# First full hand-synchronised kernel: conformer conv layer, multiscale pool layer, two conv FFNs, with split-float32r matmuls

A Trainium2 kernel in raw Bass, reviewed for correctness before it was run.

## The reference

~~~python
import jax, jax.numpy as jnp
from jax import lax
import numpy as np
D_MODEL = 1024
BATCH = 1
SEQ = 512
DEPTH = 2
N_MIXERS = 2
N_A_LAYERS = (DEPTH + 1) // 2
N_B_LAYERS = DEPTH // 2
CONV_KERNEL = 31
POOL_WINDOWS = (2, 4, 8, 16)
N_POOL_GROUPS = len(POOL_WINDOWS)
POOL_GROUP_DIM = D_MODEL // N_POOL_GROUPS
D_FF = ((8 * D_MODEL // 3 + 127) // 128) * 128
FFN_CONV_KERNEL = 3
RMS_EPS = 1e-6
LN_EPS = 1e-5
kernel_name = "hybrid_conformerconv_msnpool_convffn"
def rmsnorm(x, g):
    xf = x.astype(jnp.float32)
    y = xf * lax.rsqrt(jnp.mean(xf * xf, axis=-1, keepdims=True) + RMS_EPS)
    return (y * g.astype(jnp.float32)).astype(x.dtype)
def layernorm(x, g, b):
    xf = x.astype(jnp.float32)
    mu = jnp.mean(xf, axis=-1, keepdims=True)
    var = jnp.mean(jnp.square(xf - mu), axis=-1, keepdims=True)
    y = (xf - mu) * lax.rsqrt(var + LN_EPS)
    return (y * g.astype(jnp.float32) + b.astype(jnp.float32)).astype(x.dtype)
def causal_dwconv(x, w, b):
    k, c = w.shape
    y = lax.conv_general_dilated(
        x, w[:, None, :].astype(x.dtype),
        window_strides=(1,), padding=((k - 1, 0),),
        dimension_numbers=("NWC", "WIO", "NWC"),
        feature_group_count=c)
    return y + b
def conformer_conv_module(h, w_pw1, b_pw1, w_dw, b_dw, ln_g, ln_b, w_pw2, b_pw2):
    d = h.shape[-1]
    a = jnp.einsum("bsd,de->bse", h, w_pw1) + b_pw1
    u = a[..., :d] * jax.nn.sigmoid(a[..., d:])
    u = causal_dwconv(u, w_dw, b_dw)
    u = jax.nn.silu(layernorm(u, ln_g, ln_b))
    return jnp.einsum("bsd,de->bse", u, w_pw2) + b_pw2
def multiscale_pool_mixer(h, w_grp, b_grp, scale):
    bsz, s, d = h.shape
    hf = h.astype(jnp.float32)
    cs = jnp.concatenate(
        [jnp.zeros((bsz, 1, d), jnp.float32), lax.cumsum(hf, axis=1)], axis=1)
    t = jnp.arange(s)
    outs = []
    for g, w in enumerate(POOL_WINDOWS):
        sl = slice(g * POOL_GROUP_DIM, (g + 1) * POOL_GROUP_DIM)
        c = cs[..., sl]
        lagged = jnp.pad(c[:, : s + 1 - w], ((0, 0), (w - 1, 0), (0, 0)))
        win_sum = c[:, 1:] - lagged
        cnt = jnp.minimum(t + 1, w).astype(jnp.float32)[None, :, None]
        outs.append(win_sum / cnt - hf[..., sl])
    pooled = jnp.stack(outs, axis=2).astype(h.dtype)
    mixed = jnp.einsum("bsgc,gce->bsge", pooled, w_grp).reshape(bsz, s, d)
    return scale * (mixed + b_grp)
def conv_ffn(h, w_up, w_dw, b_dw, w_down):
    up = jnp.einsum("bsd,df->bsf", h, w_up)
    act, gate = up[..., :D_FF], up[..., D_FF:]
    act = causal_dwconv(act, w_dw, b_dw)
    return jnp.einsum("bsf,fd->bsd", jax.nn.silu(act) * gate, w_down)
def setup_inputs(seed: int = 0) -> dict:
    key = jax.random.key(seed)
    ks = jax.random.split(key, 24)
    f32 = jnp.float32
    D, G, Cg = D_MODEL, N_POOL_GROUPS, POOL_GROUP_DIM
    nrm = lambda k, shape, sc: jax.random.normal(k, shape, f32) * sc
    gain = lambda k, shape: 1.0 + 0.05 * jax.random.normal(k, shape, f32)
    return {
        "x": jax.random.normal(ks[0], (BATCH, SEQ, D), f32),
        "norm_mix": gain(ks[1], (DEPTH, D)),
        "norm_ffn": gain(ks[2], (DEPTH, D)),
        "conv_w_pw1": nrm(ks[3], (N_A_LAYERS, D, 2 * D), D ** -0.5),
        "conv_b_pw1": nrm(ks[4], (N_A_LAYERS, 2 * D), 0.02),
        "conv_w_dw": nrm(ks[5], (N_A_LAYERS, CONV_KERNEL, D), CONV_KERNEL ** -0.5),
        "conv_b_dw": nrm(ks[6], (N_A_LAYERS, D), 0.02),
        "conv_ln_g": gain(ks[7], (N_A_LAYERS, D)),
        "conv_ln_b": nrm(ks[8], (N_A_LAYERS, D), 0.02),
        "conv_w_pw2": nrm(ks[9], (N_A_LAYERS, D, D), D ** -0.5),
        "conv_b_pw2": nrm(ks[10], (N_A_LAYERS, D), 0.02),
        "pool_w": nrm(ks[11], (N_B_LAYERS, G, Cg, Cg), Cg ** -0.5),
        "pool_b": nrm(ks[12], (N_B_LAYERS, D), 0.02),
        "pool_scale": gain(ks[13], (N_B_LAYERS, D)),
        "ffn_w_up": nrm(ks[14], (DEPTH, D, 2 * D_FF), D ** -0.5),
        "ffn_w_dw": nrm(ks[15], (DEPTH, FFN_CONV_KERNEL, D_FF), FFN_CONV_KERNEL ** -0.5),
        "ffn_b_dw": nrm(ks[16], (DEPTH, D_FF), 0.02),
        "ffn_w_down": nrm(ks[17], (DEPTH, D_FF, D), D_FF ** -0.5),
        "final_norm": gain(ks[18], (D,)),
    }
def reference(x, norm_mix, norm_ffn, conv_w_pw1, conv_b_pw1, conv_w_dw, conv_b_dw,
              conv_ln_g, conv_ln_b, conv_w_pw2, conv_b_pw2, pool_w, pool_b, pool_scale,
              ffn_w_up, ffn_w_dw, ffn_b_dw, ffn_w_down, final_norm):
    ia, ib = 0, 0
    for i in range(DEPTH):
        h = rmsnorm(x, norm_mix[i])
        if i % N_MIXERS == 0:
            x = x + conformer_conv_module(
                h, conv_w_pw1[ia], conv_b_pw1[ia], conv_w_dw[ia], conv_b_dw[ia],
                conv_ln_g[ia], conv_ln_b[ia], conv_w_pw2[ia], conv_b_pw2[ia])
            ia += 1
        else:
            x = x + multiscale_pool_mixer(h, pool_w[ib], pool_b[ib], pool_scale[ib])
            ib += 1
        h = rmsnorm(x, norm_ffn[i])
        x = x + conv_ffn(h, ffn_w_up[i], ffn_w_dw[i], ffn_b_dw[i], ffn_w_down[i])
    return rmsnorm(x, final_norm)
_drawn_inputs = setup_inputs
def setup_inputs(seed=0):
    import zlib
    import numpy as np
    out = dict(_drawn_inputs(seed))
    spreads = {}
    factors = {'conv_b_pw1': 4.253,
     'conv_ln_b': 5.035,
     'conv_b_pw2': 3.193,
     'pool_b': 4.289,
     'ffn_b_dw': 4.644}
    for name, (base, spread) in spreads.items():
        noise = np.random.default_rng([zlib.crc32(name.encode()), seed]).standard_normal(out[name].shape)
        drawn = base * np.exp(spread * noise) if base else spread * noise
        out[name] = __import__('jax').numpy.asarray(drawn.astype(out[name].dtype))
    for name, factor in factors.items():
        out[name] = (out[name] * factor).astype(out[name].dtype)
    return out
~~~

## The kernel

A first version; none has passed the check yet.

The kernel runs the whole two-layer network on one core with channels on partitions and time on the free axis. Each float32 operand of the projections and the diagonal matmuls is split into a rounded float32r part and a remainder, and three matmul passes recover near-float32 products. In PW1 and UP, RMS scaling is applied after the projections, so matmuls can start before the statistics are ready. The depthwise convolution is shared between diagonal matmuls on TensorE and multiply-adds on VectorE, and weights stream through two slots ordered by counting semaphores.

~~~python
import concourse.bass as bass
from concourse import mybir
from contextlib import ExitStack
P = 128
D = 1024
T = 512
FF = 2816
KD = D // P
KF = FF // P
UNIT = 8 * 2 * P
DOWN_K = KF // 2
DOWN_UNIT = DOWN_K * P
POOL_UNIT = 2 * 2 * 2 * P
TAPS = 31
PAD = TAPS - 1
WINDOWS = (2, 4, 8, 16)
RMS_EPS = 1e-6
LN_EPS = 1e-5
DEPTH = 2
PW1_STEPS = 4
PW2_STEPS = 2
UP_STEPS = KF // 2
DOWN_STEPS = KD
M_PW1 = 0
M_PW2 = M_PW1 + PW1_STEPS
M_UP = [M_PW2 + PW2_STEPS, 0]
M_DOWN = [M_UP[0] + UP_STEPS, 0]
M_POOL = M_DOWN[0] + DOWN_STEPS
M_UP[1] = M_POOL + 1
M_DOWN[1] = M_UP[1] + UP_STEPS
DRAINED_PW1, DRAINED_UP, DRAINED_POOL = 0, (PW1_STEPS, PW1_STEPS + UP_STEPS + 2), PW1_STEPS + UP_STEPS
X_PW2, X_DOWN, X_POOL = 0, (KD, 3 * KD), 2 * KD
H_IN, H_PW2, H_POOL = 0, KD, 2 * KD
Q_IN, Q_PW2, Q_DOWN, Q_POOL = 0, KD, (2 * KD, 4 * KD), 3 * KD
S_IN, S_PW2, S_DOWN, S_POOL = 0, KD + 1, (2 * (KD + 1), 4 * (KD + 1)), 3 * (KD + 1)
COL = {}
_at = 0
for _name, _n in [("mix0", KD), ("mix1", KD), ("ffn0", KD), ("ffn1", KD), ("final", KD), ("b_pw1", 2 * KD),
                  ("b_dw", KD), ("ln_g", KD), ("ln_b", KD), ("b_pw2", KD), ("pool_b", KD), ("pool_s", KD),
                  ("w_dw", KD * TAPS), ("ffn_dw", DEPTH * KF * 4)]:
    COL[_name] = _at
    _at += _n
N_COLS = _at
PE_TAPS = [12, 12, 12, 15]
MAX_PE_TAPS = max(PE_TAPS)
BANK_SUM, BANK_CONV, BANK_MEAN = 4, 5, 7
def build(nc, x_in, vecs, ident_in, w_pw1, w_pw2, w_up, w_down, w_pool, out):
    f32, f32r = mybir.dt.float32, mybir.dt.float32r
    ALU, ACT = mybir.AluOpType, mybir.ActivationFunctionType
    MUL, ADD, SUB = ALU.mult, ALU.add, ALU.subtract
    ctx = ExitStack()
    with ctx:
        at = [nc.sbuf_base]
        def place(name, shape, dt, offset=None):
            size = 4
            for n in shape[1:]:
                size *= n
            size = (size + 31) // 32 * 32
            if offset is None:
                offset = at[0]
                at[0] += size
            return nc.alloc_sbuf_tensor_at(name, shape, dt, offset=offset)
        at[0] = (at[0] + 31) // 32 * 32
        par = place("par", [P, N_COLS], f32)
        ident = place("ident", [P, P], f32)
        ones = place("ones", [P, P], f32)
        eps = place("eps", [P, 2], f32)
        inv_count = place("inv_count", [P, 16], f32)
        x_res = place("x_res", [P, KD, T], f32)
        h_hi = place("h_hi", [P, KD, T], f32r)
        h_lo = place("h_lo", [P, KD, T], f32r)
        w_raw = [place(f"w_raw{s}", [P, UNIT], f32) for s in range(2)]
        w_hi = [place(f"w_hi{s}", [P, UNIT], f32r) for s in range(2)]
        w_lo = [place(f"w_lo{s}", [P, UNIT], f32r) for s in range(2)]
        rms = place("rms", [P, T], f32)
        sumsq = place("sumsq", [P, T], f32)
        sq = place("sq", [P, 2, T], f32)
        act_in = place("act_in", [P, 2, 2 + T], f32)
        y = place("y", [P, 2, T], f32)
        U_HI = at[0]
        u_hi = place("u_hi", [P, KF, T], f32r)
        U_LO = at[0]
        u_lo = place("u_lo", [P, KF, T], f32r)
        v_hi, v_lo = u_lo[:, 0:KD, :], u_lo[:, KD:2 * KD, :]
        conv_out = place("conv_out", [P, KD, T], f32, U_HI)
        o = U_HI + KD * T * 4
        glu = place("glu", [P, 2, PAD + T], f32, o)
        glu_hi = place("glu_hi", [P, 2, PAD + T], f32r, o + 4352)
        glu_lo = place("glu_lo", [P, 2, PAD + T], f32r, o + 2 * 4352)
        tap_sum = place("tap_sum", [P, 2, T], f32, o + 3 * 4352)
        val = place("val", [P, 2, T], f32, o + 3 * 4352 + 4096)
        gate = place("gate", [P, 2, T], f32, o + 3 * 4352 + 2 * 4096)
        tap_hi = place("tap_hi", [P, KD * TAPS], f32r, U_LO)
        tap_lo = place("tap_lo", [P, KD * TAPS], f32r, U_LO + 1024)
        diag_hi = [place(f"diag_hi{t}", [P, MAX_PE_TAPS, P], f32r, U_LO + 2048 + t * MAX_PE_TAPS * 512) for t in range(2)]
        diag_lo = [place(f"diag_lo{t}", [P, MAX_PE_TAPS, P], f32r, U_LO + 2048 + (2 + t) * MAX_PE_TAPS * 512) for t in range(2)]
        mean = place("mean", [P, T], f32, o)
        rstd = place("rstd", [P, T], f32, o + 2048)
        pool_h = place("pool_h", [P, 2, 16 + T], f32, U_HI)
        win_a = place("win_a", [P, 2, 16 + T], f32, U_HI + 4224)
        win_b = place("win_b", [P, 2, 16 + T], f32, U_HI + 2 * 4224)
        pooled = place("pooled", [P, 2, T], f32, U_HI + 3 * 4224)
        out_sb = place("out_sb", [P, KD, T], f32, U_HI)
        bank = [ctx.enter_context(nc.psum_tensor(f"bank{b}", [P, T], f32)) for b in range(8)]
        def sem(name):
            return ctx.enter_context(nc.semaphore(name))
        def sems(name, n=2):
            return [sem(f"{name}{i}") for i in range(n)]
        par_loaded, ident_loaded, out_stored = sem("par_loaded"), sem("ident_loaded"), sem("out_stored")
        x_loaded = sems("x_loaded", 4)
        raw_loaded = sems("raw_loaded")
        w_rounded = sems("w_rounded")
        w_split = sems("w_split")
        unit_done = sems("unit_done")
        drained = sems("drained", 4)
        x_updated, h_rounded, h_split = sem("x_updated"), sem("h_rounded"), sem("h_split")
        squared, summed = sem("squared"), sem("summed")
        stat_mm, root_done, rms_ready = sem("stat_mm"), sem("root_done"), sem("rms_ready")
        consts_set, memory_cleared = sem("consts_set"), sem("memory_cleared")
        taps_split, tap_rounded = sem("taps_split"), sem("tap_rounded")
        diag_ready = sems("diag_ready")
        gate_ready, glu_done = sems("gate_ready"), sems("glu_done")
        glu_rounded, glu_split = sems("glu_rounded"), sems("glu_split")
        tap_step = sems("tap_step")
        conv_mm, conv_drained = sems("conv_mm"), sem("conv_drained")
        mean_mm, mean_ready, centred = sem("mean_mm"), sem("mean_ready"), sem("centred")
        dev_squared, dev_summed = sem("dev_squared"), sem("dev_summed")
        std_ready, rstd_ready = sem("std_ready"), sem("rstd_ready")
        normed, swished, v_rounded, v_split = sem("normed"), sem("swished"), sem("v_rounded"), sem("v_split")
        tap2_done, tap1_done, conv3_done = sems("tap2_done"), sems("tap1_done"), sems("conv3_done")
        silu_done, act_scaled = sems("silu_done"), sems("act_scaled")
        u_rounded, u_split = sems("u_rounded"), sems("u_split")
        pool_step, pooled_done = sem("pool_step"), sem("pooled_done")
        out_ready = sem("out_ready")
        def col(name, i, n=1):
            return par[:, bass.ds(COL[name] + i, n)]
        def flat(ap):
            return ap.rearrange("p a t -> p (a t)")
        def chunk(tensor, c):
            return flat(tensor[:, bass.ds(c, 1), :])
        def as_f32(ap):
            return ap.bitcast(f32)
        block = ctx.enter_context(nc.Block())
        @block.sync
        def _(sp):
            sp.dma_start(par[:, :], vecs).then_inc(par_loaded, 16)
            sp.dma_start(x_res[:, 0:2, :], x_in[:, 0:2, :]).then_inc(x_loaded[0], 16)
            def load_step(source, first, m, columns, wait=True):
                for s in range(2):
                    if wait:
                        sp.wait_ge(w_split[s], m)
                    sp.dma_start(w_raw[s][:, 0:columns], source[first + s]).then_inc(raw_loaded[s], 16)
            load_step(w_pw1, 0, M_PW1, UNIT, wait=False)
            for q in range(1, 4):
                sp.dma_start(x_res[:, 2 * q:2 * q + 2, :], x_in[:, 2 * q:2 * q + 2, :]).then_inc(x_loaded[q], 16)
            sp.dma_start(ident[:, :], ident_in).then_inc(ident_loaded, 16)
            with sp.Fori(1, PW1_STEPS) as i:
                load_step(w_pw1, 2 * i, M_PW1 + i, UNIT)
            with sp.Fori(0, PW2_STEPS) as i:
                load_step(w_pw2, 2 * i, M_PW2 + i, UNIT)
            for layer in range(DEPTH):
                if layer == 1:
                    load_step(w_pool, 0, M_POOL, POOL_UNIT)
                with sp.Fori(0, UP_STEPS) as i:
                    load_step(w_up, 2 * i + 2 * UP_STEPS * layer, M_UP[layer] + i, UNIT)
                with sp.Fori(0, DOWN_STEPS) as e:
                    load_step(w_down, 2 * e + 2 * DOWN_STEPS * layer, M_DOWN[layer] + e, DOWN_UNIT)
            for c in range(KD):
                sp.wait_ge(out_ready, c + 1)
                sp.dma_start(out[:, c, :], out_sb[:, c, :]).then_inc(out_stored, 16)
            sp.wait_ge(out_stored, 16 * KD)
        @block.gpsimd
        def _(pool):
            nc.gpsimd.memset(ones[:, :], 1.0).then_inc(consts_set, 1)
            nc.gpsimd.memset(eps[:, 0:1], RMS_EPS).then_inc(consts_set, 1)
            nc.gpsimd.memset(eps[:, 1:2], LN_EPS).then_inc(consts_set, 1)
            nc.gpsimd.memset(act_in[:, :, 0:2], 0.0).then_inc(consts_set, 1)
            nc.gpsimd.memset(glu[:, :, 0:PAD], 0.0).then_inc(consts_set, 1)
            for t in range(max(WINDOWS) - 1):
                nc.gpsimd.memset(inv_count[:, t:t + 1], 1.0 / (t + 1)).then_inc(consts_set, 1)
        CONSTS = 5 + max(WINDOWS) - 1
        @block.scalar
        def _(act):
            def round_unit(s, m, columns, first=False):
                act.wait_ge(raw_loaded[s], 16 * (m + 1))
                if not first:
                    act.wait_ge(unit_done[s], m)
                nc.scalar.activation(w_hi[s][:, 0:columns], w_raw[s][:, 0:columns], ACT.Copy).then_inc(w_rounded[s], 1)
            def round_x(c, norm, s_index, t):
                if norm is not None:
                    nc.scalar.activation(chunk(h_hi, c), chunk(x_res, c), ACT.Copy, scale=col(norm, c)).then_inc(h_rounded, 1)
                act.wait_ge(summed, s_index)
                nc.scalar.activation(sq[:, t, :], chunk(x_res, c), ACT.Square).then_inc(squared, 1)
            def root(n):
                act.wait_ge(stat_mm, n + 1)
                nc.scalar.activation(rms[:, :], bank[BANK_SUM][:, :], ACT.Sqrt, scale=1.0 / D, bias=eps[:, 0:1]).then_inc(root_done, 1)
            act.wait_ge(par_loaded, 16)
            act.wait_ge(consts_set, CONSTS)
            for c in range(KD):
                act.wait_ge(x_loaded[c // 2], 16)
                round_x(c, "mix0", S_IN + max(c, 1), c % 2)
                if c == 1:
                    for s in range(2):
                        round_unit(s, M_PW1, UNIT, first=True)
                if c == 5:
                    nc.scalar.activation(tap_hi[:, :], par[:, COL["w_dw"]:COL["w_dw"] + KD * TAPS], ACT.Copy).then_inc(tap_rounded, 1)
            root(0)
            def diagonals(i, t):
                if i == 0 and t == 0:
                    act.wait_ge(ident_loaded, 16)
                    act.wait_ge(taps_split, 1)
                if i:
                    act.wait_ge(conv_mm[t], i)
                for k in range(PE_TAPS[i]):
                    w = (2 * i + t) * TAPS + k
                    nc.scalar.activation(diag_hi[t][:, k, :], ident[:, :], ACT.Copy, scale=as_f32(tap_hi[:, w:w + 1])).then_inc(diag_ready[t], 1)
                    nc.scalar.activation(diag_lo[t][:, k, :], ident[:, :], ACT.Copy, scale=as_f32(tap_lo[:, w:w + 1])).then_inc(diag_ready[t], 1)
            diagonals(0, 0)
            for i in range(PW1_STEPS):
                round_unit(0, M_PW1 + i + 1, UNIT)
                for t in range(2):
                    act.wait_ge(drained[2 + t], DRAINED_PW1 + i + 1)
                    nc.scalar.activation(gate[:, t, :], gate[:, t, :], ACT.Sigmoid, bias=col("b_pw1", KD + 2 * i + t)).then_inc(gate_ready[t], 1)
                for t in range(2):
                    act.wait_ge(glu_done[t], i + 1)
                    if i:
                        act.wait_ge(conv_mm[t], i)
                    nc.scalar.activation(glu_hi[:, t, :], glu[:, t, :], ACT.Copy).then_inc(glu_rounded[t], 1)
                round_unit(1, M_PW1 + i + 1, UNIT)
                if i == 0:
                    diagonals(0, 1)
                else:
                    diagonals(i, 0)
                    diagonals(i, 1)
            act.wait_ge(mean_mm, 1)
            nc.scalar.activation(mean[:, :], bank[BANK_MEAN][:, :], ACT.Copy, scale=1.0 / D).then_inc(mean_ready, 1)
            for c in range(KD):
                act.wait_ge(centred, c + 1)
                if c >= 2:
                    act.wait_ge(dev_summed, c - 1)
                nc.scalar.activation(sq[:, c % 2, :], conv_out[:, c, :], ACT.Square).then_inc(dev_squared, 1)
            act.wait_ge(dev_summed, KD)
            nc.scalar.activation(rstd[:, :], bank[BANK_SUM][:, :], ACT.Sqrt, scale=1.0 / D, bias=eps[:, 1:2]).then_inc(std_ready, 1)
            for c in range(KD):
                act.wait_ge(normed, c + 1)
                nc.scalar.activation(conv_out[:, c, :], conv_out[:, c, :], ACT.Silu, scale=col("ln_g", c), bias=col("ln_b", c)).then_inc(swished, 1)
                act.wait_ge(swished, c + 1)
                nc.scalar.activation(v_hi[:, c, :], conv_out[:, c, :], ACT.Copy).then_inc(v_rounded, 1)
            def pw2_step(j, next_m):
                for s in range(2):
                    for t in range(2):
                        c = 4 * j + 2 * s + t
                        act.wait_ge(x_updated, X_PW2 + c + 1)
                        round_x(c, "ffn0", S_PW2 + c, t)
                    round_unit(s, next_m, UNIT)
            for j in range(PW2_STEPS):
                pw2_step(j, M_PW2 + j + 1)
            def up_step(layer, i, columns):
                m, f = M_UP[layer], DRAINED_UP[layer]
                n = layer * UP_STEPS
                for t in range(2):
                    act.wait_ge(drained[t], f + i + 1)
                    w = COL["ffn_dw"] + 4 * (layer * KF + t) + 8 * i
                    nc.scalar.activation(y[:, t, :], act_in[:, t, 2:2 + T], ACT.Identity,
                                         scale=par[:, bass.ds(w + 2, 1)], bias=par[:, bass.ds(w + 3, 1)]).then_inc(tap2_done[t], 1)
                round_unit(0, m + i + 1, columns)
                for t in range(2):
                    act.wait_ge(conv3_done[t], n + i + 1)
                    nc.scalar.activation(y[:, t, :], y[:, t, :], ACT.Silu).then_inc(silu_done[t], 1)
                for t in range(2):
                    act.wait_ge(drained[2 + t], f + i + 1)
                    nc.scalar.activation(chunk(u_hi, 2 * i + t), y[:, t, :], ACT.Copy).then_inc(u_rounded[t], 1)
                round_unit(1, m + i + 1, columns)
            def down_step(layer, j, columns):
                m = M_DOWN[layer]
                for t in range(2):
                    round_unit(0, m + 2 * j + t + 1, columns[t])
                    act.wait_ge(x_updated, X_DOWN[layer] + 2 * j + t + 1)
                    round_x(2 * j + t, None, S_DOWN[layer] + 2 * j + t, t)
                    round_unit(1, m + 2 * j + t + 1, columns[t])
            for layer in range(DEPTH):
                if layer == 1:
                    root(2)
                    for c in range(KD):
                        act.wait_ge(pooled_done, c + 1)
                        nc.scalar.activation(v_hi[:, c, :], pooled[:, c % 2, :], ACT.Copy).then_inc(v_rounded, 1)
                    for s in range(2):
                        for e in range(4 * s, 4 * s + 4):
                            act.wait_ge(x_updated, X_POOL + e + 1)
                            round_x(e, "ffn1", S_POOL + e, e % 2)
                        round_unit(s, M_UP[1], UNIT)
                root(1 if layer == 0 else 3)
                with act.Fori(0, UP_STEPS - 1) as i:
                    up_step(layer, i, UNIT)
                up_step(layer, UP_STEPS - 1, DOWN_UNIT)
                with act.Fori(0, DOWN_STEPS // 2 - 1) as j:
                    down_step(layer, j, (DOWN_UNIT, DOWN_UNIT))
                j = DOWN_STEPS // 2 - 1
                if layer == 0:
                    down_step(layer, j, (DOWN_UNIT, POOL_UNIT))
                else:
                    m = M_DOWN[1] + 2 * j + 1
                    for t in range(2):
                        if t == 0:
                            round_unit(0, m, DOWN_UNIT)
                        act.wait_ge(x_updated, X_DOWN[1] + 2 * j + t + 1)
                        round_x(2 * j + t, None, S_DOWN[1] + 2 * j + t, t)
                        if t == 0:
                            round_unit(1, m, DOWN_UNIT)
            root(4)
        @block.vector
        def _(dve):
            V = nc.vector
            def split_unit(s, m, columns):
                dve.wait_ge(w_rounded[s], m + 1)
                V.tensor_tensor(w_lo[s][:, 0:columns], w_raw[s][:, 0:columns], as_f32(w_hi[s][:, 0:columns]), SUB).then_inc(w_split[s], 1)
            def clear_sums():
                V.memset(sumsq[:, :], 0.0).then_inc(summed, 1)
            def split_x(c, norm, h_index, q_index, s_index, t):
                if norm is not None:
                    dve.wait_ge(h_rounded, h_index + 1)
                    V.scalar_tensor_tensor(chunk(h_lo, c), chunk(x_res, c), col(norm, c), as_f32(chunk(h_hi, c)), MUL, SUB).then_inc(h_split, 1)
                dve.wait_ge(squared, q_index + 1)
                dve.wait_ge(summed, s_index + 1)
                V.tensor_tensor(sumsq[:, :], sumsq[:, :], sq[:, t, :], ADD).then_inc(summed, 1)
            def inverse(n):
                dve.wait_ge(root_done, n + 1)
                V.reciprocal(rms[:, :], rms[:, :]).then_inc(rms_ready, 1)
                dve.wait_ge(rms_ready, n + 1)
            clear_sums()
            dve.wait_ge(par_loaded, 16)
            for c in range(KD):
                dve.wait_ge(x_loaded[c // 2], 16)
                split_x(c, "mix0", H_IN + c, Q_IN + c, S_IN + c, c % 2)
                if c == 1:
                    for s in range(2):
                        split_unit(s, M_PW1, UNIT)
                if c == 5:
                    dve.wait_ge(tap_rounded, 1)
                    V.tensor_tensor(tap_lo[:, :], par[:, COL["w_dw"]:COL["w_dw"] + KD * TAPS], as_f32(tap_hi[:, :]), SUB).then_inc(taps_split, 1)
            inverse(0)
            dve.wait_ge(consts_set, CONSTS)
            steps_before = [sum(TAPS - n for n in PE_TAPS[:i]) for i in range(PW1_STEPS)]
            def taps(i):
                for k in range(PE_TAPS[i], TAPS):
                    for t in range(2):
                        c = 2 * i + t
                        src, w = glu[:, t, k:k + T], col("w_dw", c * TAPS + k)
                        if k == PE_TAPS[i]:
                            V.tensor_scalar(tap_sum[:, t, :], src, w, col("b_dw", c), MUL, ADD).then_inc(tap_step[t], 1)
                        else:
                            dve.wait_ge(tap_step[t], steps_before[i] + k - PE_TAPS[i])
                            V.scalar_tensor_tensor(tap_sum[:, t, :], src, w, tap_sum[:, t, :], MUL, ADD).then_inc(tap_step[t], 1)
            def conv_sum(i):
                for t in range(2):
                    dve.wait_ge(tap_step[t], steps_before[i] + TAPS - PE_TAPS[i])
                    dve.wait_ge(conv_mm[t], i + 1)
                    V.tensor_tensor(conv_out[:, 2 * i + t, :], bank[BANK_CONV + t][:, :], tap_sum[:, t, :], ADD).then_inc(conv_drained, 1)
            for i in range(PW1_STEPS):
                for t in range(2):
                    dve.wait_ge(unit_done[0], M_PW1 + i + 1)
                    V.tensor_tensor(val[:, t, :], bank[t][:, :], rms[:, :], MUL).then_inc(drained[t], 1)
                split_unit(0, M_PW1 + i + 1, UNIT)
                if i:
                    taps(i - 1)
                for t in range(2):
                    dve.wait_ge(unit_done[1], M_PW1 + i + 1)
                    V.tensor_tensor(gate[:, t, :], bank[2 + t][:, :], rms[:, :], MUL).then_inc(drained[2 + t], 1)
                if i:
                    conv_sum(i - 1)
                for t in range(2):
                    dve.wait_ge(gate_ready[t], i + 1)
                    dve.wait_ge(drained[t], DRAINED_PW1 + i + 1)
                    V.scalar_tensor_tensor(glu[:, t, PAD:PAD + T], val[:, t, :], col("b_pw1", 2 * i + t), gate[:, t, :], ADD, MUL).then_inc(glu_done[t], 1)
                for t in range(2):
                    dve.wait_ge(glu_rounded[t], i + 1)
                    V.tensor_tensor(glu_lo[:, t, :], glu[:, t, :], as_f32(glu_hi[:, t, :]), SUB).then_inc(glu_split[t], 1)
                split_unit(1, M_PW1 + i + 1, UNIT)
            taps(PW1_STEPS - 1)
            conv_sum(PW1_STEPS - 1)
            dve.wait_ge(mean_ready, 1)
            for c in range(KD):
                V.tensor_tensor(conv_out[:, c, :], conv_out[:, c, :], mean[:, :], SUB).then_inc(centred, 1)
            clear_sums()
            dve.wait_ge(std_ready, 1)
            V.reciprocal(rstd[:, :], rstd[:, :]).then_inc(rstd_ready, 1)
            dve.wait_ge(rstd_ready, 1)
            def split_v(c):
                dve.wait_ge(v_rounded, c + 1)
                V.tensor_tensor(v_lo[:, c, :], conv_out[:, c, :], as_f32(v_hi[:, c, :]), SUB).then_inc(v_split, 1)
            for c in range(KD):
                V.tensor_tensor(conv_out[:, c, :], conv_out[:, c, :], rstd[:, :], MUL).then_inc(normed, 1)
                if c >= 2:
                    split_v(c - 2)
            split_v(KD - 2)
            split_v(KD - 1)
            for j in range(PW2_STEPS):
                for s in range(2):
                    for t in range(2):
                        c = 4 * j + 2 * s + t
                        dve.wait_ge(unit_done[s], M_PW2 + j + 1)
                        V.scalar_tensor_tensor(x_res[:, c, :], bank[2 * s + t][:, :], col("b_pw2", c), x_res[:, c, :], ADD, ADD).then_inc(x_updated, 1)
                    for t in range(2):
                        c = 4 * j + 2 * s + t
                        split_x(c, "ffn0", H_PW2 + c, Q_PW2 + c, S_PW2 + c, t)
                    split_unit(s, M_PW2 + j + 1, UNIT)
            def up_step(layer, i, columns):
                m = M_UP[layer]
                n = layer * UP_STEPS
                w = [COL["ffn_dw"] + 4 * (layer * KF + t) + 8 * i for t in range(2)]
                for t in range(2):
                    dve.wait_ge(unit_done[0], m + i + 1)
                    V.tensor_tensor(act_in[:, t, 2:2 + T], bank[t][:, :], rms[:, :], MUL).then_inc(drained[t], 1)
                split_unit(0, m + i + 1, columns)
                for t in range(2):
                    dve.wait_ge(tap2_done[t], n + i + 1)
                    V.scalar_tensor_tensor(y[:, t, :], act_in[:, t, 1:1 + T], par[:, bass.ds(w[t] + 1, 1)], y[:, t, :], MUL, ADD).then_inc(tap1_done[t], 1)
                for t in range(2):
                    dve.wait_ge(tap1_done[t], n + i + 1)
                    V.scalar_tensor_tensor(y[:, t, :], act_in[:, t, 0:T], par[:, bass.ds(w[t], 1)], y[:, t, :], MUL, ADD).then_inc(conv3_done[t], 1)
                for t in range(2):
                    dve.wait_ge(silu_done[t], n + i + 1)
                    V.tensor_tensor(y[:, t, :], y[:, t, :], rms[:, :], MUL).then_inc(act_scaled[t], 1)
                for t in range(2):
                    dve.wait_ge(act_scaled[t], n + i + 1)
                    dve.wait_ge(unit_done[1], m + i + 1)
                    V.tensor_tensor(y[:, t, :], bank[2 + t][:, :], y[:, t, :], MUL).then_inc(drained[2 + t], 1)
                for t in range(2):
                    dve.wait_ge(u_rounded[t], n + i + 1)
                    V.tensor_tensor(chunk(u_lo, 2 * i + t), y[:, t, :], as_f32(chunk(u_hi, 2 * i + t)), SUB).then_inc(u_split[t], 1)
                split_unit(1, m + i + 1, columns)
            def down_step(layer, j, columns):
                m = M_DOWN[layer]
                for t in range(2):
                    e = 2 * j + t
                    if columns[t]:
                        split_unit(0, m + e + 1, columns[t])
                    dve.wait_ge(unit_done[1], m + e + 1)
                    V.tensor_tensor(chunk(x_res, e), bank[t][:, :], chunk(x_res, e), ADD).then_inc(x_updated, 1)
                    split_x(e, None, None, Q_DOWN[layer] + e, S_DOWN[layer] + e, t)
                    if columns[t]:
                        split_unit(1, m + e + 1, columns[t])
            def split_pooled(c):
                dve.wait_ge(v_rounded, KD + c + 1)
                V.tensor_tensor(v_lo[:, c, :], pooled[:, c % 2, :], as_f32(v_hi[:, c, :]), SUB).then_inc(v_split, 1)
            for layer in range(DEPTH):
                if layer == 1:
                    inverse(2)
                    for buffer in (pool_h, win_a, win_b):
                        V.memset(buffer[:, :, 0:16], 0.0).then_inc(pool_step, 1)
                    steps = 3
                    for c in range(KD):
                        group, t = c // 2, c % 2
                        w = WINDOWS[group]
                        V.scalar_tensor_tensor(pool_h[:, t, 16:], x_res[:, c, :], col("mix1", c), rms[:, :], MUL, MUL).then_inc(pool_step, 1)
                        steps += 1
                        dve.wait_ge(pool_step, steps)
                        src, reach, dst = pool_h, 1, win_a
                        while reach < w:
                            V.tensor_tensor(dst[:, t, 16:], src[:, t, 16:], src[:, t, 16 - reach:16 - reach + T], ADD).then_inc(pool_step, 1)
                            steps += 1
                            dve.wait_ge(pool_step, steps)
                            src, dst = dst, (win_b if dst is win_a else win_a)
                            reach *= 2
                        V.tensor_tensor(dst[:, t, 16:16 + w - 1], src[:, t, 16:16 + w - 1], inv_count[:, 0:w - 1], MUL).then_inc(pool_step, 1)
                        steps += 1
                        dve.wait_ge(pool_step, steps)
                        if c >= 2:
                            dve.wait_ge(v_rounded, KD + c - 1)
                        V.tensor_tensor(pooled[:, t, 0:w - 1], dst[:, t, 16:16 + w - 1], pool_h[:, t, 16:16 + w - 1], SUB).then_inc(pool_step, 1)
                        V.scalar_tensor_tensor(pooled[:, t, w - 1:T], src[:, t, 16 + w - 1:16 + T], 1.0 / w, pool_h[:, t, 16 + w - 1:16 + T], MUL, SUB).then_inc(pooled_done, 1)
                        steps += 1
                        if c >= 1:
                            split_pooled(c - 1)
                    split_pooled(KD - 1)
                    clear_sums()
                    for s in range(2):
                        for b in range(4):
                            e = 4 * s + b
                            dve.wait_ge(unit_done[s], M_POOL + 1)
                            V.tensor_scalar(pooled[:, b % 2, :], bank[b][:, :], col("pool_b", e), col("pool_s", e), ADD, MUL).then_inc(drained[b], 1)
                            dve.wait_ge(drained[b], DRAINED_POOL + s + 1)
                            V.tensor_tensor(x_res[:, e, :], pooled[:, b % 2, :], x_res[:, e, :], ADD).then_inc(x_updated, 1)
                            if b % 2:
                                for c in (e - 1, e):
                                    split_x(c, "ffn1", H_POOL + c, Q_POOL + c, S_POOL + c, c % 2)
                        split_unit(s, M_UP[1], UNIT)
                inverse(1 if layer == 0 else 3)
                with dve.Fori(0, UP_STEPS - 1) as i:
                    up_step(layer, i, UNIT)
                up_step(layer, UP_STEPS - 1, DOWN_UNIT)
                clear_sums()
                with dve.Fori(0, DOWN_STEPS // 2 - 1) as j:
                    down_step(layer, j, (DOWN_UNIT, DOWN_UNIT))
                down_step(layer, DOWN_STEPS // 2 - 1, (DOWN_UNIT, POOL_UNIT if layer == 0 else 0))
            inverse(4)
            for c in range(KD):
                V.scalar_tensor_tensor(out_sb[:, c, :], x_res[:, c, :], col("final", c), rms[:, :], MUL, MUL).then_inc(out_ready, 1)
        @block.tensor
        def _(pe):
            M = nc.tensor
            def three_passes(dst, s, w_at, hi, lo, start, stop):
                a, b = w_hi[s][:, w_at:w_at + P], w_lo[s][:, w_at:w_at + P]
                M.matmul(dst, a, hi, start=start, stop=False)
                M.matmul(dst, a, lo, start=False, stop=False)
                return M.matmul(dst, b, hi, start=False, stop=stop)
            def unit(s, m, hi, lo, before=None):
                pe.wait_ge(w_split[s], m + 1)
                for k in range(KD):
                    if before:
                        before(k)
                    for t in range(2):
                        last = three_passes(bank[2 * s + t][:, :], s, (2 * k + t) * P, hi[:, k, :], lo[:, k, :], k == 0, k == KD - 1)
                last.then_inc(unit_done[s], 1)
            def wait_drained(banks, count):
                for b in banks:
                    pe.wait_ge(drained[b], count)
            def sum_channels(n):
                pe.wait_ge(summed, (KD + 1) * (n + 1))
                M.matmul(bank[BANK_SUM][:, :], ones[:, :], sumsq[:, :], start=True, stop=True).then_inc(stat_mm, 1)
            def h_chunks(first):
                def before(k):
                    if k == 0 or k >= 6:
                        pe.wait_ge(h_split, first + max(k + 1, 6))
                return before
            def v_chunks(first):
                def before(k):
                    pe.wait_ge(v_split, first + k + 1)
                return before
            def tensor_taps(i):
                n = PE_TAPS[i]
                for t in range(2):
                    pe.wait_ge(diag_ready[t], 2 * sum(PE_TAPS[:i + 1]))
                    pe.wait_ge(glu_split[t], i + 1)
                    if i:
                        pe.wait_ge(conv_drained, 2 * (i - 1) + t + 1)
                    for k in range(n):
                        hi, lo = glu_hi[:, t, k:k + T], glu_lo[:, t, k:k + T]
                        dst = bank[BANK_CONV + t][:, :]
                        M.matmul(dst, diag_hi[t][:, k, :], hi, start=k == 0, stop=False)
                        M.matmul(dst, diag_hi[t][:, k, :], lo, start=False, stop=False)
                        last = M.matmul(dst, diag_lo[t][:, k, :], hi, start=False, stop=k == n - 1)
                    last.then_inc(conv_mm[t], 1)
            def sum_for_mean(i):
                for c in (2 * i, 2 * i + 1):
                    pe.wait_ge(conv_drained, c + 1)
                    last = M.matmul(bank[BANK_MEAN][:, :], ones[:, :], conv_out[:, c, :], start=c == 0, stop=c == KD - 1)
                if i == PW1_STEPS - 1:
                    last.then_inc(mean_mm, 1)
            pe.wait_ge(consts_set, CONSTS)
            for i in range(PW1_STEPS):
                for s in range(2):
                    if i:
                        wait_drained((2 * s, 2 * s + 1), DRAINED_PW1 + i)
                    unit(s, M_PW1 + i, h_hi, h_lo, (lambda k: pe.wait_ge(h_split, H_IN + k + 1)) if i == 0 and s == 0 else None)
                    if i == 0 and s == 0:
                        sum_channels(0)
                if i >= 2:
                    sum_for_mean(i - 2)
                if i:
                    tensor_taps(i - 1)
            sum_for_mean(PW1_STEPS - 2)
            tensor_taps(PW1_STEPS - 1)
            sum_for_mean(PW1_STEPS - 1)
            for c in range(KD):
                pe.wait_ge(dev_squared, c + 1)
                M.matmul(bank[BANK_SUM][:, :], ones[:, :], sq[:, c % 2, :], start=c == 0, stop=c == KD - 1).then_inc(dev_summed, 1)
            for j in range(PW2_STEPS):
                for s in range(2):
                    if j:
                        pe.wait_ge(x_updated, X_PW2 + 4 * (j - 1) + 2 * s + 2)
                    unit(s, M_PW2 + j, v_hi, v_lo, v_chunks(0) if j == 0 and s == 0 else None)
            def up_step(layer, i, norm=None):
                h = h_chunks(H_PW2 if layer == 0 else H_POOL)
                for s in range(2):
                    wait_drained((2 * s, 2 * s + 1), DRAINED_UP[layer] + i)
                    unit(s, M_UP[layer] + i, h_hi, h_lo, h)
                    if s == 0 and norm is not None:
                        sum_channels(norm)
            def down_step(layer, j):
                for t in range(2):
                    e = 2 * j + t
                    pe.wait_ge(drained[t], DRAINED_UP[layer] + UP_STEPS)
                    pe.wait_ge(x_updated, X_DOWN[layer] + e - 1)
                    for s in range(2):
                        pe.wait_ge(w_split[s], M_DOWN[layer] + e + 1)
                        for b in range(2):
                            pe.wait_ge(u_split[b], UP_STEPS * layer + ((DOWN_K + 1) // 2 if s == 0 else UP_STEPS))
                        for k in range(DOWN_K):
                            kk = s * DOWN_K + k
                            last = three_passes(bank[t][:, :], s, k * P, u_hi[:, kk, :], u_lo[:, kk, :], kk == 0, kk == KF - 1)
                        last.then_inc(unit_done[s], 1)
            for layer in range(DEPTH):
                if layer == 1:
                    sum_channels(2)
                    for s in range(2):
                        pe.wait_ge(w_split[s], M_POOL + 1)
                        for b in range(4):
                            if s:
                                wait_drained((b,), DRAINED_POOL + s)
                            group = 2 * s + b // 2
                            pe.wait_ge(v_split, KD + 2 * group + 2)
                            for k in range(2):
                                c = 2 * group + k
                                last = three_passes(bank[b][:, :], s, ((b // 2) * 2 + k) * 2 * P + (b % 2) * P, v_hi[:, c, :], v_lo[:, c, :], k == 0, k == 1)
                        last.then_inc(unit_done[s], 1)
                up_step(layer, 0, norm=1 if layer == 0 else 3)
                with pe.Fori(1, UP_STEPS) as i:
                    up_step(layer, i)
                with pe.Fori(0, DOWN_STEPS // 2) as j:
                    down_step(layer, j)
            sum_channels(4)
def _columns(v):
    return v.reshape(-1, P).T
def kernel(**inputs):
    import numpy as np
    import concourse.bacc as bacc
    from concourse.bass_utils import run_bass_kernel_spmd
    a = {k: np.asarray(v) for k, v in inputs.items()}
    w_dw = a["conv_w_dw"][0].reshape(TAPS, KD, P).transpose(2, 1, 0).reshape(P, KD * TAPS)
    ffn_dw = np.concatenate([a["ffn_w_dw"], a["ffn_b_dw"][:, None, :]], axis=1)
    ffn_dw = ffn_dw.reshape(DEPTH, 4, KF, P).transpose(3, 0, 2, 1).reshape(P, DEPTH * KF * 4)
    vecs = np.concatenate(
        [_columns(v) for v in (a["norm_mix"][0], a["norm_mix"][1], a["norm_ffn"][0], a["norm_ffn"][1], a["final_norm"],
                               a["conv_b_pw1"][0], a["conv_b_dw"][0], a["conv_ln_g"][0], a["conv_ln_b"][0],
                               a["conv_b_pw2"][0], a["pool_b"][0], a["pool_scale"][0])] + [w_dw, ffn_dw], axis=1)
    pw1 = a["conv_w_pw1"][0].reshape(KD, P, 2, PW1_STEPS, 2 * P).transpose(3, 2, 1, 0, 4).reshape(2 * PW1_STEPS, P, UNIT)
    pw2 = a["conv_w_pw2"][0].reshape(KD, P, 2 * PW2_STEPS, 2 * P).transpose(2, 1, 0, 3).reshape(2 * PW2_STEPS, P, UNIT)
    up = a["ffn_w_up"].reshape(DEPTH, KD, P, 2, UP_STEPS, 2 * P).transpose(0, 4, 3, 2, 1, 5).reshape(DEPTH * 2 * UP_STEPS, P, UNIT)
    down = a["ffn_w_down"].reshape(DEPTH, 2, DOWN_K, P, DOWN_STEPS, P).transpose(0, 4, 1, 3, 2, 5).reshape(DEPTH * 2 * DOWN_STEPS, P, DOWN_UNIT)
    pool = a["pool_w"][0].reshape(2, 2, 2, P, 2 * P).transpose(0, 3, 1, 2, 4).reshape(2, P, POOL_UNIT)
    arrays = {
        "x": a["x"][0].reshape(T, KD, P).transpose(2, 1, 0),
        "vecs": vecs,
        "ident": np.eye(P, dtype=np.float32),
        "w_pw1": pw1, "w_pw2": pw2, "w_up": up, "w_down": down, "w_pool": pool,
    }
    arrays = {k: np.ascontiguousarray(v) for k, v in arrays.items()}
    nc = bacc.Bacc("TRN2", target_bir_lowering=False, num_devices=1)
    args = [nc.dram_tensor(k, v.shape, mybir.dt.float32, kind="ExternalInput").ap() for k, v in arrays.items()]
    out = nc.dram_tensor("out", (P, KD, T), mybir.dt.float32, kind="ExternalOutput").ap()
    build(nc, *args, out)
    r = run_bass_kernel_spmd(nc, [arrays], core_ids=[0])
    return np.ascontiguousarray(r.results[0]["out"].transpose(2, 1, 0).reshape(1, T, D))
~~~

## The check

The check is the build for the chip, then a run in the instruction-level simulator with its race detector on. The run must end, and the outputs must be finite and agree with the reference within bounds. The ways it can end:

A. it passes
B. a data race: two accesses to the same memory (SBUF, PSUM or DRAM) that nothing orders, a PSUM bank conflict among them
C. a semaphore race: a wait that different increments can meet, or an increment or clear that is not ordered with a wait and can change what the wait sees
D. deadlock or hang: instructions wait on each other for ever, whether the build finds the cycle, the simulator stops, or the run times out
E. NaN or inf turns up in an output or on the way
F. wrong values: finite, but they differ from the reference by more than the check allows
G. a read of memory that was never written or still holds another tile's data, or an access out of bounds
H. the build refuses the kernel: no space, an operand or instruction that the hardware rules do not allow, or a check of the builder such as low-precision accumulation
I. the chip stops the program with an error

## The review, before the run

**Weight slots.** Unit numbers run PW1 0–3, PW2 4–5, UP 6–16, DOWN 17–24, POOL 25, UP 26–36, DOWN 37–44. ScalarE rounding, VectorE splitting and the SP loads each cover 0–44 once per slot, with matching column counts.
- A load into `w_raw[s]` waits for `w_split[s]` to reach `m`, so only one DMA per semaphore is in flight.
- `w_hi` waits on `unit_done[s]`. `w_lo` inherits that order through `w_rounded`.

**Counter bases.**
- `summed` gains nine per norm (one clear, eight adds). This fits `(KD + 1) * (n + 1)` and bases 0, 9, 18, 27, 36.
- `drained` reaches 4 after PW1, 15 after the first UP, 17 after the pool and 28 after the second UP, as `DRAINED_UP` and `DRAINED_POOL` require.
- `squared`, `h_rounded`, `x_updated` and `v_rounded` also agree with their bases.
- For `sq`, waiting on `S + c` means chunk `c-2` has been added.

**PSUM.**
- Banks 0–3 carry no `drained` increment in PW2. The next UP is still safe: `first + max(k + 1, 6)` waits for `h_split` 14, after VectorE read banks 0 and 1. The wait for 16 at k=7 covers banks 2 and 3 before slot 1 starts.
- In DOWN, `X_DOWN[layer] + e - 1` means output `e-2` has left the same bank.
- Conv banks 5 and 6 wait on `conv_drained`. Bank 4 passes through ScalarE before each reuse. Bank 7 is read only after `mean_mm`.

**PW1 cycle.** ScalarE at step i waits for `conv_mm[t]` ≥ i. TensorE issues `tensor_taps(i-1)` after its step-i units, which need only splits and bank drains from step i−1. `diag_ready` thresholds 24, 48, 72 and 102 match production. `tap_step` bases 0, 19, 38 and 57 are right. No cycle was found there, or in UP, DOWN or the pool.

**Aliased memory.**
- The main layout ends 208064 bytes past `nc.sbuf_base`. The Trainium skill's SBUF page leaves about 208 KiB (212992) usable.
- The conv scratch ends at `U_HI+41728`, inside 45056. The diagonals end at `U_LO+32768`.
- `mean` and `rstd` replace `glu` only after `mean_mm`. `v_hi`/`v_lo` replace the diagonals after the same point. The pool buffers replace `u_hi` after `inverse(2)`, which follows TensorE's last DOWN matmul. `out_sb` follows `inverse(4)`.

**Same-engine dependencies.** The in-place chains on `y`, `tap_sum`, `sumsq`, `rms`, the pool windows and `conv_out` each have an explicit wait or a round trip through another engine. ScalarE overwriting `y` relies on `drained[t]` following the previous `u_lo` subtraction in VectorE order. The head of `pooled` signals `pool_step` while ScalarE waits on `pooled_done` from the next VectorE instruction. Both need only in-order completion, which the skill's PSUM page supports by calling the VectorE queue strict FIFO.

**Initialisation and indices.** The 30-column `glu` pad, the 2-column `act_in` pad and the 16-column pool pads are zeroed before use. `consts_set` totals 20, equal to `CONSTS`. The highest parameter column is 527 of 528.

**Values.** Host layouts for all five weight tensors match the kernel's offsets. Depthwise tap order, all biases, pool counts (`inv_count` for the first w−1 positions, then 1/w) and the LayerNorm order agree with the reference. Dropping lo·lo should leave error near float32 level.

**Least trusted place.** Operand legality cannot be settled from the code. `glu_hi[:, t, k:k + T]` feeds float32r matmuls at odd element offsets; the skill's SBUF page asks only for element alignment, so it should be legal. `scale=par[:, bass.ds(w + 2, 1)]` puts a register offset on a pointer scalar, and `source[first + s]` is indexed by a loop register. After that comes the `pooled` head, if the detector treats each completion separately.

Chances: A 0.63, B 0.10, C 0.03, D 0.04, E 0.01, F 0.05, G 0.03, H 0.10, I 0.01.

Forecast: A

## The result

The version failed with a data race.

~~~text
RaceCondition: Single-core race (core 0)
WRITE(pooled_88) without proper synchronization with prior op READ(pooled_88) which is DVE instruction #520, but this WRITE is only synchronized with DVE instructions through #519.
Prior Instruction I-1973 : DVE TensorTensor wait:S[v_rounded]>=15 out=[dt.float32r@u_lo_69_set+7168:[[11264, 128], [1, 512]]] in=[dt.float32@pooled_88_set:[[1024, 128], [1, 512]], dt.float32@u_lo_69_set+3072:[[11264, 128], [1, 512]]] op=AluOpType.subtract  update:S[v_split]++1
Current Instruction I-1978 : DVE TensorScalarPtr wait:S[unit_done0]>=26 out=[dt.float32@pooled_88_set:[[1024, 128], [1, 512]]] in=[dt.float32@bank0_set:[[512, 128], [1, 512]], dt.float32@par_49_set+88:[[528, 128], [1, 1]], dt.float32@par_49_set+96:[[528, 128], [1, 1]]] op0=AluOpType.add reverse0=False op1=AluOpType.mult reverse1=False apply_transpose=False is_tensor_scalar_addr=False is_scalar_tensor_tensor=False is_tensor_tensor_scan=False negate_second_output=False  update:S[drained0]++1
~~~

## The repair

A later version passed the same check. Against the failing version:

~~~diff
--- before.py
+++ after.py
@@ -474,6 +474,7 @@
                             split_pooled(c - 1)
                     split_pooled(KD - 1)
                     clear_sums()
+                    dve.wait_ge(v_split, 2 * KD)
                     for s in range(2):
                         for b in range(4):
                             e = 4 * s + b
~~~

## Why

`pooled` does two jobs in layer 1. In the channel loop it holds the pooled signal, which `split_pooled(c)` reads. In the drain loop that follows it is scratch for the projection result. The first write of the second job is not ordered after the last reads of the first.

The tool's prior instruction waits for `v_rounded` ≥ 15. In `dve.wait_ge(v_rounded, KD + c + 1)` that is c = 6, since 8 + 6 + 1 = 15. Its output offset 7168 is 14 × 512, which is `v_lo` chunk 6 inside `u_lo`. So it is `split_pooled(6)`, reading half 0 of `pooled`.

The current instruction is `V.tensor_scalar(pooled[:, b % 2, :], bank[b][:, :], ...)` with s = 0 and b = 0. It reads `bank0`, waits for `unit_done0` ≥ 26 = `M_POOL + 1`, and writes the same half 0.

The order on VectorE at the end of the channel loop is:
- the `pooled_done` instruction of c = 7;
- `split_pooled(6)`;
- `split_pooled(7)`;
- the memset of `clear_sums()`;
- the drain write.

Two waits could prove that `split_pooled(6)` has finished before that write, and both fall short.

The first is in `split_pooled(7)`, which waits for `v_rounded` ≥ 16. ScalarE makes that increment after `act.wait_ge(pooled_done, c + 1)` with c = 7. So it proves VectorE finished through the `pooled_done` instruction of c = 7, which stands directly before `split_pooled(6)`. This fits "only synchronized with DVE instructions through #519" with the read at #520.

The second is `unit_done[0]`. TensorE's slot-0 pool matmuls wait on `pe.wait_ge(v_split, KD + 2 * group + 2)`. For s = 0 the groups are 0 and 1, so the highest threshold is 12. The first eight counts come from `split_v`, so 12 proves only `split_pooled(3)`. Group 3, to which `split_pooled(6)` belongs, is in slot 1.

Inside the channel loop the same reuse is covered. Each trip waits on `pool_step` for an instruction issued after `split_pooled(c - 2)`, and the message counts completion as a watermark along VectorE's order. The loop's end has no such wait. In the drain loop b = 1 is covered too: `dve.wait_ge(drained[b], DRAINED_POOL + s + 1)` for b = 0 proves an instruction later than `split_pooled(7)`. The b = 2 write to half 0 follows `split_x`, whose `h_rounded` wait depends on `x_updated` from the add that read that half. So only the b = 0, s = 0 write lacks an edge.

The repair is the single line `dve.wait_ge(v_split, 2 * KD)`. Eight increments from `split_v` and eight from `split_pooled` make 16, so the wait passes only when `split_pooled(7)` has finished, and with it `split_pooled(6)`. This is a true ordering edge, not a silenced check. It cannot deadlock, because every `v_split` increment comes from earlier VectorE instructions that depend on nothing after the wait. The diff has no other line, and the version with it passed, so nothing else in the kernel had to change for this check.

A wait for 15 would also prove `split_pooled(6)`, and b = 1 is covered as above; that is not run. The failing run does not show any value read wrongly: the message reports a missing order, not a wrong result.

## On a chip

Harm on a chip is unlikely, but nothing shown proves its absence. The read comes first on one engine, two further 512-column VectorE instructions stand between it and the write, and the Trainium skill's page "VectorE: DVE Perf Modes" says the next operation does not start until the pipe empties, though one that is not held starts earlier. That page measures stale data for a same-engine read after a write, removed by one intervening operation, and gives no measurement of one instruction's write after an earlier instruction's read.

## The review in hindsight

The review listed the in-place chains as safe: "`y`, `tap_sum`, `sumsq`, `rms`, the pool windows and `conv_out` each have an explicit wait or a round trip through another engine." `pooled` is not in that list. Its reuse as drain scratch was never traced.

By name, `pooled` was examined only for its head, with the step "Both need only in-order completion, which the skill's PSUM page supports by calling the VectorE queue strict FIFO." For the head this held, because `pooled_done` comes from a later VectorE instruction. For the drain write it was not enough: the detector wants a wait that proves completion, and program order alone did not satisfy it here.

Listing every access to `pooled` would have shown the gap. The last reads are `split_pooled(6)` and `split_pooled(7)`, and the next write waits on `unit_done[0]`. Following that semaphore back to `KD + 2 * group + 2` with group 1 gives 12, while `split_pooled(6)` raises `v_split` to 15.

The review named the `pooled` head as a secondary doubt, in the right buffer, but on the wrong pair of accesses, and gave B 0.10.

## What to carry to other kernels

When a buffer changes its job between two loops, find the last read of the old job and the first write of the new one, and name the wait that proves the read finished, even if one engine does both. A loop body can order its own reuse through waits in the next trip, and that protection ends with the last trip. When the only link is through another engine's semaphore, follow it back with numbers: a unit that waits for just part of the data may prove nothing about the rest.
